# A change to a kernel

A Trainium2 kernel in Tile for eight cores. Each change is traced through the code before it is run; then its result is given, and at the end why.

## The inputs

From the reference program:

~~~python
D_MODEL = 1024
BATCH = 1
SEQ = 1024
DEPTH = 2
N_MEM = 256
D_MAIN = D_MODEL
N_POOL_GROUPS = 4
POOL_WINDOWS = (2, 4, 8, 16)
POOL_GROUP = D_MAIN // N_POOL_GROUPS
FOX_HEADS = 16
FOX_HEAD_DIM = D_MAIN // FOX_HEADS
MEM_HEADS = 4
MEM_HEAD_DIM = 128
D_MEM = MEM_HEADS * MEM_HEAD_DIM
D_MIX = D_MAIN + D_MEM
D_IN = 2 * D_MIX
N_A = DEPTH // 2
N_B = DEPTH - N_A
Q_BLOCK = 128
ALPHA = (2 * DEPTH) ** 0.25
BETA = (8 * DEPTH) ** -0.25
LN_EPS = 1e-5
kernel_name = "yoco_pool_fox_memory_deepnorm"
_drawn_inputs = setup_float32
def setup_float32(seed: int = 0) -> dict:
    key = jax.random.key(0)
    ks = jax.random.split(key, 12)
    x = jax.random.normal(ks[0], (BATCH, SEQ, D_MODEL), jnp.float32)
    mem = jax.random.normal(ks[1], (BATCH, N_MEM, D_MODEL), jnp.float32)
    w_in = jax.random.normal(ks[2], (DEPTH, D_MODEL, D_IN), jnp.float32) * D_MODEL ** -0.5
    w_mem_kv = jax.random.normal(ks[3], (DEPTH, D_MODEL, 2 * D_MEM), jnp.float32) * D_MODEL ** -0.5
    w_out = jax.random.normal(ks[4], (DEPTH, D_MIX, D_MODEL), jnp.float32) * (D_MIX ** -0.5 * BETA)
    ln_g = 1.0 + 0.02 * jax.random.normal(ks[5], (DEPTH, D_MODEL), jnp.float32)
    ln_b = 0.02 * jax.random.normal(ks[6], (DEPTH, D_MODEL), jnp.float32)
    pool_w = jax.random.normal(ks[7], (N_A, N_POOL_GROUPS, POOL_GROUP, POOL_GROUP), jnp.float32) * POOL_GROUP ** -0.5
    pool_scale = 1.0 + 0.1 * jax.random.normal(ks[8], (N_A, D_MAIN), jnp.float32)
    w_kv_shared = jax.random.normal(ks[9], (D_MODEL, 2 * D_MAIN + FOX_HEADS), jnp.float32) * D_MODEL ** -0.5
    b_forget = jax.random.uniform(ks[10], (FOX_HEADS,), jnp.float32, 1.0, 5.0)
    return {"x": x, "mem": mem, "w_in": w_in, "w_mem_kv": w_mem_kv, "w_out": w_out,
            "ln_g": ln_g, "ln_b": ln_b, "pool_w": pool_w, "pool_scale": pool_scale,
            "w_kv_shared": w_kv_shared, "b_forget": b_forget}
def setup_float32(seed=0):
    import zlib
    import numpy as np
    out = dict(_drawn_inputs(seed))
    spreads = {}
    factors = {'mem': 3.305,
     'w_mem_kv': 3.125,
     'pool_scale': 4.015,
     'b_forget': 22.04,
     'w_kv_shared': 3.273}
    for name, (base, spread) in spreads.items():
        noise = np.random.default_rng([zlib.crc32(name.encode()), seed]).standard_normal(out[name].shape)
        drawn = base * np.exp(spread * noise) if base else spread * noise
        out[name] = __import__('jax').numpy.asarray(drawn.astype(out[name].dtype))
    for name, factor in factors.items():
        out[name] = (out[name] * factor).astype(out[name].dtype)
    return out
def setup_inputs():
    return {k: jnp.asarray(v).astype(jnp.bfloat16) for k, v in setup_float32(0).items()}
~~~

## The kernel

This version passes the check below. Parts that the changes do not touch are left out, as marked.

~~~python
import ml_dtypes
import numpy as np
import concourse.bass as bass
from concourse import mybir
bf = mybir.dt.bfloat16
f32 = mybir.dt.float32
f32r = mybir.dt.float32r
ALU = mybir.AluOpType
ACT = mybir.ActivationFunctionType
AX = mybir.AxisListType
D = 1024
ALPHA = 4.0 ** 0.25
EPS = 1e-5
NEG = -1e30
MEM_SCALE = 128.0 ** -0.5
# ... lines 16 to 33 left out
def _pair_table():
    p = np.arange(128)[:, None]
    q = np.arange(128)[None, :]
    same, other = (p == q).astype(np.float32), (np.abs(p - q) == 64).astype(np.float32)
    t = np.concatenate([0.5 * (same + other), 0.5 * (same - other)], axis=1)
    return t.astype(ml_dtypes.bfloat16)
def kernel(tc, ins, outs):
    nc = tc.nc
    bands_d = nc.inline_tensor(_band_table(), name="bands")
    pair_d = nc.inline_tensor(_pair_table(), name="pairs")
# ... lines 44 to 50 stand in the diff
    ):
        _body(tc, nc, ins, outs, bands_d, pair_d, P, W, PT, PA, PB)
class Plan:
# ... lines 54 to 111 stand in the diff
    rmem1 = P.tile([128, 2, 4, 64], bf, name="rmem1")
    og = [[P.tile([128, 8, 256], bf, name=f"og{a}{i}") for i in range(2)] for a in range(2)]
    def wcols(src, off, n):
        return src[:, bass.ds(off, n)].rearrange("(c p) n -> p c n", p=128)
    def load(eng, name, src, off, n, tag=None):
        t = P.tile([128, 8, n], bf, name=name, tag=tag or name)
        eng.dma_start(out=t[:], in_=wcols(src, off, n))
# ... lines 119 to 126 left out
    w_mk, w_mv, w_qm, w_gm = [None] * 2, [None] * 2, [None] * 2, [None] * 2
    w_u = load(ACTE, "w_u", w_in[0], g * 256, 256)
    xT = P.tile([128, 8, 512], bf, name="xT")
# ... lines 130 to 133 left out
    w_qm[0] = load(SP, "w_qm0", w_in[0], 1024 + g * 128, 128)
    xh = P.tile([16, 1024], bf, name="xh")
    POOL.dma_start(out=xh[:], in_=x[0, bass.ds(r * 496, 16), :])
    band = P.tile([128, 288], bf, name="band")
    POOL.dma_start(out=band[:], in_=bands_d[bass.ds(pid, 1), :, :].rearrange("o p n -> (o p) n"))
# ... lines 139 to 144 left out
    w_gm[0] = load(SP, "w_gm0", w_in[0], 2560 + g * 128, 128)
    w_mv[0] = load(SP, "w_mv0", w_mkv[0], 512 + g * 128, 128)
    ones = P.tile([128, 128], f32, name="ones")
# ... lines 148 to 158 left out
    ident = P.tile([128, 128], bf, name="ident")
    POOL.tensor_copy(ident[:], identf[:])
    vecs = P.tile([32, 128], bf, name="vecs")
    POOL.memset(vecs[:], 0.0)
    POOL.dma_start(out=vecs[0:8, :], in_=ins["ln_g"][0].rearrange("(c p) -> c p", p=128))
    POOL.dma_start(out=vecs[8:16, :], in_=ins["ln_b"][0].rearrange("(c p) -> c p", p=128))
    POOL.dma_start(
        out=vecs[16:18, :], in_=ins["pool_scale"][0, bass.ds(g * 256, 256)].rearrange("(c p) -> c p", p=128)
# ... lines 167 to 172 stand in the diff
    a_hi = float(ml_dtypes.bfloat16(ALPHA))
    a_lo = float(ml_dtypes.bfloat16(ALPHA - a_hi))
    POOL.tensor_scalar(a_id[:, 0, :], identf[:], a_hi, None, ALU.mult)
    POOL.tensor_scalar(a_id[:, 1, :], identf[:], a_lo, None, ALU.mult)
    def load_wout(l, groups):
        t = P.tile([128, 12, 1024], bf, name=f"w_out{l}")
        src = w_out[l].rearrange("(c p) n -> p c n", p=128)
        for eng, a, b in groups:
            eng.dma_start(out=t[:, a:b, :], in_=src[:, a:b, :])
# ... lines 182 to 192 stand in the diff
            s = cc.sems[sems[key]]
            inc = cc.remote_dma_broadcast_einops(out, in_, remote_sem=s, **kw)
            return lambda: cc.wait_inc(s, inc, acquire=[out])
        v_aug = P.tile([128, 8, 2, 65], bf, name="v_aug")
        POOL.memset(v_aug[:, :, :, 64:65], 2.0)
# ... lines 198 to 201 left out
        for t in range(4):
            DVE.memset(q_aug[t][64:128, :, :], 0.0)
            DVE.memset(q_aug[t][64:68, :, :], 1.0)
# ... lines 205 to 212 stand in the diff
            return PA.tile([128, 512], dt, name=name, tag="a")
        def warm(n):
            ps = pa("ps_warm")
            for _ in range(n):
                PE.matmul(ps[:], lhsT=zeros[:, 0:128], rhs=zeros[:], start=True, stop=True)
# ... lines 218 to 224 stand in the diff
            o = P.tile([128, 512], bf, name=name, tag=tag)
            DVE.scalar_tensor_tensor(o[:], t[:], 1.0, ps, ALU.add, ALU.mult)
            return o
        def mem_k(l):
            mkT = P.tile([128, 256], f32r, name=f"mkT{l}", tag="mkT")
            ps = pa("ps_mk")
# ... lines 231 to 234 left out
        def mem_v(l):
            mv = P.tile([128, 2, 128], bf, name=f"mv{l}", tag="mv")
# ... lines 237 to 245 left out
        def mem_q(l, rhs):
# ... lines 247 to 249 left out
            qT = P.tile([128, 512], f32r, name=f"qmT{l}", tag="qmT")
# ... lines 251 to 257 left out
        def mem_scores(qT, mkT, halves=(0, 1)):
            out = []
            for i in halves:
                S = pb("ps_ms")
                nm = W.tile([128, 2], f32, name="nm", tag="nm")
                sm = W.tile([128, 2], f32, name="sm", tag="sm")
                p = W.tile([128, 2, 256], bf, name="pm", tag="pm")
                for b in range(2):
                    o = (2 * i + b) * 128
                    PE.matmul(S[:, b * 256 : b * 256 + 256], lhsT=qT[:, o : o + 128], rhs=mkT[:], start=True, stop=True)
                DVE.tensor_reduce(
                    nm[:], S[:, 0:512].rearrange("p (b n) -> p b n", b=2), axis=AX.X, op=ALU.max, negate=True
                )
                POOL.tensor_scalar(nm[:], nm[:], MEM_SCALE, None, ALU.mult)
                for b in range(2):
                    ACTE.activation(
                        p[:, b, :], S[:, b * 256 : b * 256 + 256], ACT.Exp, bias=nm[:, b : b + 1],
                        scale=MEM_SCALE, accum_out=sm[:, b : b + 1],
                    )
                out.append((p, sm))
            return out
# ... lines 279 to 301 left out
        ps = pa("ps_zh")
# ... lines 303 to 319 left out
        qT = mem_q(0, xcol0)
        pmT = P.tile([128, 2, 512], bf, name="pmT")
        for j in range(2):
            ps = pa("ps_pm")
            js = slice(j * 128, (j + 1) * 128)
            for b in range(4):
# ... lines 326 to 331 left out
                if b == 0:
                    for c in range(8):
                        PE.matmul(
                            head, lhsT=w_u[:, c, js], rhs=zh[:, c, :], start=False, stop=(c == 7),
                            skip_group_check=True,
                        )
                else:
                    PE.matmul(
                        head, lhsT=u[:, b - 1, js], rhs=band[:, 256:272], start=False, stop=True,
                        skip_group_check=True,
                    )
            (DVE.tensor_copy if j else ACTE.copy)(pmT[:, j, :], ps[:])
        ps = pa("ps_vec", bf)
        PE.transpose(ps[:, 0:32], vecs[:], ident[0:32, 0:32])
        vecT = P.tile([128, 32], f32, name="vecT")
        DVE.tensor_copy(vecT[:, 0:16], ps[:, 0:16])
# ... lines 348 to 373 stand in the diff
        POOL.dma_start(out=wo0[:, 8:12, :], in_=src[:, 8:12, :])
        gate = mem_gate(0, xcol0)
        mem_norm(p)
        mv = mem_v(0)
        zps = [pb(f"ps_z{n}") for n in range(2)]
# ... lines 379 to 387 stand in the diff
        POOL.dma_start(out=w_vf[:, :, 0:128], in_=wcols(kv, 1024 + pid * 128, 128))
        with nc.allow_non_contiguous_dma(reason="two forget columns"):
            POOL.dma_start(out=w_vf[:, :, 128:130], in_=wcols(kv, 2048 + pid * 2, 2))
        w_k = load(POOL, "w_k", kv, pid * 128, 128)
        bfg_b = P.tile([128, 2], bf, name="bfg_b")
# ... lines 393 to 407 stand in the diff
            for i in range(4):
                out0(8 + i, n, from_half(rmem0, i, slice(None)))
            DVE.bn_stats(st[:, n, :], zps[n][:, 0:512])
        warm(9)
        mvr = W.tile([128, 2], f32, name="mvar0", tag="mvar")
        DVE.bn_aggr(mvr[:], st[:].rearrange("p a b -> p (a b)"))
        rs = W.tile([128, 1], f32, name="rs0", tag="rs")
# ... lines 415 to 446 stand in the diff
        def held_load(name, src, off, tag=None):
            t = P.tile([128, 8, 128], bf, name=name, tag=tag or name)
            POOL.tensor_copy(t[0:1, 0, 0:1], xg[0][0:1, 0, 0, 0:1])
            SP.dma_start(out=t[:], in_=wcols(src, off, 128))
            return t
        w_q = held_load("w_q", w_in[1], pid * 128)
        w_g1 = held_load("w_g1", w_in[1], 1536 + pid * 128)
        w_qm[1] = held_load("w_qm1", w_in[1], 1024 + g * 128, tag="w_qm0")
        w_mk[1] = held_load("w_mk1", w_mkv[1], g * 128, tag="w_mk0")
        w_gm[1] = held_load("w_gm1", w_in[1], 2560 + g * 128, tag="w_gm0")
        w_mv[1] = held_load("w_mv1", w_mkv[1], 512 + g * 128, tag="w_mv0")
        pairf = P.tile([128, 2, 128], f32, name="pairf")
# ... lines 459 to 468 left out
        def xrhs(a, c):
            return xg[c // 2][:, 4 * a : 4 * a + 4, c % 2, :]
# ... lines 471 to 506 left out
        pair = P.tile([128, 2, 128], bf, name="pair")
        lnB = P.tile([128, 2, 512], bf, name="lnB")
        wo1 = P.tile([128, 12, 1024], bf, name="w_out1", tag="w_out0")
        xmem = lambda c: xg[c // 2][:, bass.ds(r * 4, 4), c % 2, :]
        T = {}
        hold = lambda: dict(id=-1, eng="PE", end=0.0, readers=[])
        hk, hv = [hold(), hold()], [hold(), hold()]
        plan = Plan({"a": [None, None, hk[0], hk[1]], "b": hv})
        add = plan.add
# ... lines 516 to 544 left out
        def e_rows():
# ... lines 546 to 552 left out
            src = w_out[1].rearrange("(c p) n -> p c n", p=128)
# ... lines 554 to 562 left out
        f1 = add("ACT", 1.55, e_ln, [f0])
        f3 = add("DVE", 0.3, e_lf, [f1])
        f4 = add("PE", 0.35, e_pc, [f3], takes="a")
        f5 = add("DVE", 0.9, e_c3, reads=[f4])
        rows = add("SP", 3.4, e_rows, [f5])
        pair_in = add("NET", 2.5, lambda: None, [rows])
        wo1_in = add("NET", 9.0, lambda: None, [pair_in])
# ... lines 570 to 596 stand in the diff
                        (ACTE.copy if t else DVE.tensor_copy)(
# ... lines 598 to 620 stand in the diff
                PE.matmul(ps[:, 0:256], lhsT=w_mk[1][:, c, :], rhs=memT[:, c, :], start=(c == 0), stop=(c == 7))
        def e_mv():
            T["mv"] = ps = pa("ps_mv")
            for j in range(2):
                for c in range(8):
                    PE.matmul(
# ... lines 627 to 637 stand in the diff
        for i in range(2):
            d = {}
            def e_s(i=i, d=d):
                d["S"] = pb("ps_ms")
# ... lines 642 to 646 left out
            def e_x(d=d):
# ... lines 648 to 651 left out
            def e_n(d=d):
                POOL.tensor_scalar(d["nm"][:], d["nm"][:], MEM_SCALE, None, ALU.mult)
            def e_e(i=i, d=d):
                d["sm"] = W.tile([128, 2], f32, name="sm", tag="sm")
                d["p"] = T["p"][i] = W.tile([128, 2, 256], bf, name="pm", tag="pm")
                for b in range(2):
                    ACTE.activation(
                        d["p"][:, b, :], d["S"][:, b * 256 : b * 256 + 256], ACT.Exp, bias=d["nm"][:, b : b + 1],
                        scale=MEM_SCALE, accum_out=d["sm"][:, b : b + 1],
# ... lines 661 to 675 stand in the diff
            for j in range(2):
                for b in range(4):
                    PE.transpose(
                        T["mt"][j][:, b * 128 : (b + 1) * 128], T["p"][b // 2][:, b % 2, j * 128 : (j + 1) * 128], ident[:]
                    )
        def e_my():
            T["my"] = ps = pa("ps_my")
            for j in range(2):
                PE.matmul(ps[:], lhsT=mv[:, j, :], rhs=pmT[:, j, :], start=(j == 0), stop=(j == 1))
        def e_sendmem():
# ... lines 686 to 702 stand in the diff
            qt, i = b // 2, b % 2
            for h in range(2):
                d = {}
                def e_s(b=b, qt=qt, i=i, h=h, d=d):
                    n = (b + 1) * 128
                    S = d["S"] = pb("ps_s")
                    lq = q_aug[qt][:, h, i * 128 : (i + 1) * 128]
                    for o in range(0, b * 128, 512):
                        e = min(o + 512, b * 128)
                        PE.matmul(S[:, o:e], lhsT=lq, rhs=k_aug[:, h, o:e], start=True, stop=True)
                    PE.matmul(S[:, n - 128 : n], lhsT=lq, rhs=k_aug[:, h, n - 128 : n], start=True, stop=False)
                    PE.matmul(S[:, n - 128 : n], lhsT=ident[:], rhs=mask_s[:], start=False, stop=True)
                def e_x(b=b, qt=qt, i=i, h=h, d=d):
# ... lines 716 to 723 stand in the diff
        for qt in range(4):
            def e_m(qt=qt):
                pm = T["pm", qt] = pa("ps_m")
                for h in range(2):
                    for i in range(2):
                        o = h * 256 + i * 128
                        PE.matmul(
                            pm[64:65, o : o + 128], lhsT=negm[qt][:, h, i : i + 1], rhs=ident[:], start=True, stop=True
# ... lines 732 to 739 stand in the diff
                def e_st(qt=qt, kb=kb, lo=lo):
                    st = T["st", qt, kb] = PA.tile([128, 2, 256], f32, name="ps_st", tag="a")
                    for h in range(2):
                        PE.matmul(
                            st[:, h, lo:256], lhsT=k_aug[:, h, kb * 128 : (kb + 1) * 128],
                            rhs=q_aug[qt][:, h, lo:256], start=True, stop=True,
                        )
                def e_ex(qt=qt, kb=kb, lo=lo):
                    pt = pts[qt, kb] = PT.tile([128, 2, 256], bf, name="pt")
                    ACTE.activation(pt[:, :, lo:256], T["st", qt, kb][:, :, lo:256], ACT.Exp, scale=0.125)
                def e_af(qt=qt, kb=kb, lo=lo):
                    pt = pts[qt, kb]
                    POOL.affine_select(
# ... lines 753 to 762 stand in the diff
                def e_pv(b=b, qt=qt, kbs=kbs):
                    o = T["o", b] = pa("ps_o")
                    i = b % 2
                    for h in range(2):
                        for kb in kbs:
                            PE.matmul(
                                o[:, h * 65 : h * 65 + 65], lhsT=pts[qt, kb][:, h, i * 128 : (i + 1) * 128],
                                rhs=v_aug[:, kb, h, :], start=(kb == kbs[0]), stop=(kb == kbs[-1]),
                            )
                def e_y(b=b):
# ... lines 773 to 779 stand in the diff
                    PE.transpose(T["yt", b][:, 0:128], T["yb", b][:].rearrange("p h d -> p (h d)"), ident[:])
                def e_o(b=b):
                    bs = slice((b % 4) * 128, (b % 4 + 1) * 128)
                    DVE.tensor_tensor(
# ... lines 784 to 793 stand in the diff
            for n in range(2):
                PE.matmul(
                    zt1[a][64 * n : 64 * n + 64, 0:512], lhsT=lhsT, rhs=wo1[:, i, n * 512 : (n + 1) * 512],
                    start=False, stop=(i == 7), skip_group_check=True,
                )
        def e_send(a):
            got_main1[a] = exchange(f"main1{a}", rmain1[a][:], smain1[a][:], rearrange="R p S f -> S p R f")
# ... lines 801 to 806 stand in the diff
                    PE.matmul(
                        zt[o, (c % 4) * 128 : (c % 4 + 1) * 128], lhsT=x1o[:, a, c, :],
                        rhs=ident[:], start=False, stop=False, skip_group_check=True,
                    )
            else:
                for i in range(4):
                    z_mm(a, rmem1[:, a, i, :], 8 + i)
        def e_main(a, i0):
            for i in range(i0, i0 + 4):
# ... lines 816 to 827 stand in the diff
            st = W.tile([128, 6], f32, name="st1", tag="st1")
            DVE.bn_stats(st[:], zt[:, 0:512])
            mvr = ln[a] = W.tile([128, 2], f32, name="mvar1", tag="mvar")
# ... lines 831 to 863 stand in the diff
                o = n * 512 + i * 256
                SP.dma_start(
# ... lines 866 to 881 stand in the diff
        e_main(1, 4)
# ... lines 883 to 890 stand in the diff
~~~

## The check

Each version is built for the chip and then run in the instruction-level simulator with its race detector on. The run must end, and the outputs must be finite and agree with the reference within bounds. A version can fail by a data race, a semaphore race, a deadlock, NaN or inf, wrong values, a read of memory that it has not written, or a refusal by the build. The simulator fills memory that was never written with NaN and refuses most reads of bytes that still belong to an earlier tile. Tile gives a tile its slot at its first write; tiles of one tag take their slots in the order in which the code first writes them, while other ready work may be reordered; a deadlock over slots is found when the kernel is built. The race detector takes semaphore waits and drains, with what follows from them, as order. Queue order serves between TensorE's matmuls and transposes, except in the row-tile case below; on another engine it does not order a compute instruction's write after an earlier compute instruction's read, whatever the distance. It also counts as data races, when nothing orders them, two engines on one PSUM bank and 32-partition quadrant, reads included; two matmuls from different row tiles of one tiling mode into one bank and quadrant; and two Pool instructions in which different Q7 cores both read or both write the same 16 partitions, the cores being counted from each operand's start partition. A wait on an engine's compute instruction covers its earlier compute instructions. Most reads of SBUF or PSUM bytes last written under another tensor's name are refused, padding included.

## Change 1, to the kernel above

~~~diff
--- before.py
+++ after.py
@@ -44,7 +44,7 @@
     with (
         tc.sbuf_pool(name="const", bufs=1) as P,
         tc.sbuf_pool(name="work", bufs=2) as W,
-        tc.sbuf_pool(name="pt", bufs=16) as PT,
+        tc.sbuf_pool(name="pt", bufs=20) as PT,
         tc.psum_pool(name="psa", bufs=4) as PA,
         tc.psum_pool(name="psb", bufs=2) as PB,
         tc.manual_schedule(),
@@ -54,58 +54,94 @@
     HOP = 0.15
     def __init__(self, rings):
         self.tasks = []
-        self.rings = {k: list(v) for k, v in rings.items()}
-    def add(self, eng, dur, emit, deps=(), rank=0.0, takes=(), reads=()):
+        self.rings = rings
+    def add(self, eng, dur, emit, deps=(), tail=0.0, takes=(), reads=()):
         t = dict(
             id=len(self.tasks), eng=eng, dur=dur, emit=emit, deps=[d for d in deps if d is not None],
-            rank=rank, takes=list(takes), readers=[], end=None,
+            tail=tail, takes=list(takes), readers=[], end=None,
         )
         for r in reads:
             r["readers"].append(t)
             t["deps"].append(r)
         self.tasks.append(t)
         return t
-    def run(self):
-        free, order, left = {}, [], list(self.tasks)
-        while left:
+    def gap(self, d, t):
+        return self.HOP if d["eng"] != t["eng"] else 0.0 if t["eng"] == "PE" else 0.06
+    def levels(self):
+        level = {}
+        for t in reversed(self.tasks):
+            level[t["id"]] = level.get(t["id"], t["tail"]) + t["dur"]
+            for d in t["deps"]:
+                if d["id"] >= 0:
+                    level[d["id"]] = max(level.get(d["id"], d["tail"]), level[t["id"]] + self.gap(d, t))
+        return level
+    def trial(self, rank):
+        for t in self.tasks:
+            t["end"] = None
+        rings = {k: list(v) for k, v in self.rings.items()}
+        free, order, cost = {}, [], 0.0
+        ready, waiting = [], []
+        for t in self.tasks:
+            t["left"] = sum(d["end"] is None for d in t["deps"])
+            (waiting if t["left"] else ready).append(t)
+        users = {}
+        for t in waiting:
+            for d in t["deps"]:
+                if d["end"] is None:
+                    users.setdefault(d["id"], []).append(t)
+        while ready:
             best = None
-            for t in left:
-                if any(d["end"] is None for d in t["deps"]):
-                    continue
+            for t in ready:
                 at = free.get(t["eng"], 0.0)
                 for d in t["deps"]:
-                    at = max(at, d["end"] + (0.07 if d["eng"] == t["eng"] != "PE" else 0.0 if d["eng"] == t["eng"] else self.HOP))
-                ok, used = True, {}
+                    at = max(at, d["end"] + self.gap(d, t))
+                used, ok = {}, True
                 for k in t["takes"]:
-                    held = self.rings[k][used.get(k, 0)]
+                    held = rings[k][used.get(k, 0)]
                     used[k] = used.get(k, 0) + 1
-                    if held is None:
-                        continue
-                    if any(x["end"] is None for x in held["readers"]):
-                        ok = False
-                        break
-                    at = max([at] + [x["end"] + self.HOP for x in held["readers"]])
+                    for x in held["readers"] if held else ():
+                        if x["end"] is None:
+                            ok = False
+                        else:
+                            at = max(at, x["end"] + self.HOP)
                 if ok:
-                    key = (max(at - 0.12, free.get(t["eng"], 0.0)), t["rank"], t["id"])
+                    key = (max(at - 0.12, free.get(t["eng"], 0.0)), -rank[t["id"]])
                     if best is None or key < best[0]:
                         best = (key, at, t)
-            assert best is not None, "no task can start"
+            if best is None:
+                return None, order
             _, at, t = best
             t["end"] = at + t["dur"]
-            free[t["eng"]] = t["end"]
+            cost = max(cost, t["end"] + t["tail"])
+            if t["eng"] != "NET":
+                free[t["eng"]] = t["end"]
             for k in t["takes"]:
-                self.rings[k].pop(0)
-                self.rings[k].append(t)
+                rings[k].pop(0)
+                rings[k].append(t)
             order.append((at, t))
-            left.remove(t)
-        for _, t in order:
+            ready.remove(t)
+            for u in users.get(t["id"], ()):
+                u["left"] -= 1
+                if u["left"] == 0:
+                    ready.append(u)
+        return (cost if len(order) == len(self.tasks) else None), order
+    def run(self, trials=80):
+        level = self.levels()
+        rng = np.random.default_rng(0)
+        best = None
+        for i in range(trials):
+            noise = 1.0 + (0.0 if i == 0 else 0.25) * rng.standard_normal(len(self.tasks))
+            cost, order = self.trial({t["id"]: level[t["id"]] * noise[t["id"]] for t in self.tasks})
+            if cost is not None and (best is None or cost < best[0]):
+                best = (cost, order)
+        for _, t in best[1]:
             t["emit"]()
-        return order
+        return best
 def _body(tc, nc, ins, outs, bands_d, pair_d, P, W, PT, PA, PB):
     x, mem = ins["x"], ins["mem"]
     w_in, w_mkv, w_out, kv = ins["w_in"], ins["w_mem_kv"], ins["w_out"], ins["w_kv_shared"]
     PE, DVE, ACTE, POOL, SP = nc.tensor, nc.vector, nc.scalar, nc.gpsimd, nc.sync
-    rmain0 = P.tile([128, 8, 2, 128], bf, name="rmain0")
+    rmain0 = [P.tile([128, 8, 128], bf, name=f"rmain0{j}") for j in range(2)]
     rmem0 = P.tile([128, 8, 128], bf, name="rmem0")
     xg = [P.tile([128, 8, 2, 128], bf, name=f"xg{i}") for i in range(4)]
     rmain1 = [P.tile([128, 8, 64], bf, name=f"rmain1{a}") for a in range(2)]
@@ -167,6 +203,9 @@
     )
     mask_s = P.tile([128, 128], bf, name="mask_s")
     POOL.tensor_scalar(mask_s[:], tri[:], -NEG, NEG, ALU.mult, ALU.add)
+    epsr = P.tile([128, 2], f32, name="epsr")
+    POOL.memset(epsr[:, 0:1], 0.0)
+    POOL.memset(epsr[:, 1:2], EPS / 128)
     mhalf = P.tile([128, 1], f32, name="mhalf")
     POOL.memset(mhalf[:], -0.5)
     a_id = P.tile([128, 2, 128], bf, name="a_id")
@@ -182,11 +221,11 @@
         return t
     wo0 = load_wout(0, [(SP, 0, 2), (SP, 2, 4), (SP, 4, 6), (SP, 6, 8)])
     sems = {
-        k: i for i, k in enumerate("main0 mem0 ag0 ag1 ag2 ag3 mem1 main10 main11 out00 out01 out10 out11".split())
+        k: i for i, k in enumerate("main00 main01 mem0 ag0 ag1 ag2 ag3 mem1 main10 main11 out00 out01 out10 out11".split())
     }
     with tc.collective(
         replica_groups=[list(range(8))],
-        shared_outs=[rmain0[:], rmem0[:], rmem1[:], *(t[:] for t in (*xg, *rmain1, *og[0], *og[1]))],
+        shared_outs=[rmem0[:], rmem1[:], *(t[:] for t in (*rmain0, *xg, *rmain1, *og[0], *og[1]))],
         sems=len(sems),
     ) as cc:
         def exchange(key, out, in_, tile=None, **kw):
@@ -205,8 +244,9 @@
             DVE.memset(q_aug[t][64:65, :, :], 0.0)
         smem0 = P.tile([128, 8, 128], bf, name="smem0")
         DVE.memset(smem0[:], 0.0)
-        smain0 = P.tile([128, 8, 2, 128], bf, name="smain0")
-        DVE.memset(smain0[:], 0.0)
+        smain0 = [P.tile([128, 8, 128], bf, name=f"smain0{j}") for j in range(2)]
+        for j in range(2):
+            DVE.memset(smain0[j][:], 0.0)
         pre = P.tile([128, 2, 8], f32, name="pre")
         POOL.memset(pre[:, :, 0:1], 0.0)
         def pa(name, dt=f32):
@@ -218,7 +258,7 @@
         def pb(name):
             return PB.tile([128, 1024], f32, name=name, tag="b")
         def gate_tanh(ps):
-            t = W.tile([128, 512], bf, name="gate_t", tag="gate_t")
+            t = W.tile([128, 512], bf, name="gate_t", tag="gate_t", bufs=3)
             ACTE.activation(t[:], ps, ACT.Tanh, scale=0.5)
             return t
         def gate_mul(t, ps, name, tag):
@@ -348,26 +388,26 @@
         DVE.tensor_scalar(vecT[:, 16:18], ps[:, 16:18], 0.5, None, ALU.mult)
         psc = vecT[:, 16:18]
         mkT = mem_k(0)
-        gate0, p = [], []
+        got_main0 = []
         for j in range(2):
             ps = pa("ps_g")
             for c in range(8):
                 PE.matmul(
                     ps[:], lhsT=w_g[:, c, j * 128 : (j + 1) * 128], rhs=xT[:, c, :], start=(c == 0), stop=(c == 7)
                 )
-            gate0.append(gate_mul(gate_tanh(ps[:]), ps[:], f"gate0_{j}", f"gt{j}"))
-            p += mem_scores(qT, mkT, (j,))
-        for j in range(2):
+            gate0 = gate_mul(gate_tanh(ps[:]), ps[:], f"gate0_{j}", f"gt{j}")
+            if j == 0:
+                p = mem_scores(qT, mkT)
             ps = pa("ps_mix")
             for i in range(2):
                 PE.matmul(
                     ps[:], lhsT=pw[:, i, j * 128 : (j + 1) * 128], rhs=pmT[:, i, :], start=(i == 0), stop=(i == 1)
                 )
             DVE.scalar_tensor_tensor(
-                smain0[:, bass.ds(r * 4, 4), j, :], ps[:].rearrange("p (s f) -> p s f", s=4), psc[:, j : j + 1],
-                gate0[j][:].rearrange("p (s f) -> p s f", s=4), ALU.mult, ALU.mult,
+                smain0[j][:, bass.ds(r * 4, 4), :], ps[:].rearrange("p (s f) -> p s f", s=4), psc[:, j : j + 1],
+                gate0[:].rearrange("p (s f) -> p s f", s=4), ALU.mult, ALU.mult,
             )
-        got_main0 = exchange("main0", rmain0[:], smain0[:], rearrange="R p S j f -> S p R j f")
+            got_main0.append(exchange(f"main0{j}", rmain0[j][:], smain0[j][:], rearrange="R p S f -> S p R f"))
         def from_half(buf, gg, *rest):
             return buf[(slice(None), bass.ds(r * 4 + gg, 1), *rest)].rearrange("p a f -> p (a f)")
         src = w_out[0].rearrange("(c p) n -> p c n", p=128)
@@ -379,9 +419,14 @@
         for c in range(8):
             for s in range(2):
                 PE.matmul(
-                    zps[c // 4][:, c % 4 * 128 : (c % 4 + 1) * 128], lhsT=xT[:, c, bass.ds(g * 128, 128)],
-                    rhs=a_id[:, s, :], start=(c % 4 == 0 and s == 0), stop=False, skip_group_check=True,
-                )
+                    zps[c % 2][:, c // 2 * 128 : (c // 2 + 1) * 128], lhsT=xT[:, c, bass.ds(g * 128, 128)],
+                    rhs=a_id[:, s, :], start=(c < 2 and s == 0), stop=False, skip_group_check=True,
+                )
+        def out0(i, n, lhsT):
+            PE.matmul(
+                zps[n][:, 0:512], lhsT=lhsT, rhs=wo0[:, i, :].rearrange("p (c n k) -> p n c k", n=2, k=128)[:, n],
+                start=False, stop=(i == 11), skip_group_check=True,
+            )
         mem_out(0, p, mv, gate, smem0[:, bass.ds(r * 4, 4), :])
         got_mem0 = exchange("mem0", rmem0[:], smem0[:], rearrange="R p S f -> S p R f")
         w_vf = P.tile([128, 8, 130], bf, name="w_vf")
@@ -393,15 +438,11 @@
         POOL.dma_start(
             out=bfg_b[:], in_=ins["b_forget"][bass.ds(pid * 2, 2)].unsqueeze(0).to_broadcast([128, 2])
         )
-        def out0(i, n, lhsT):
-            PE.matmul(
-                zps[n][:, 0:512], lhsT=lhsT, rhs=wo0[:, i, n * 512 : (n + 1) * 512], start=False, stop=(i == 11),
-                skip_group_check=True,
-            )
-        got_main0()
-        for i in range(8):
-            for n in range(2):
-                out0(i, n, from_half(rmain0, i // 2, i % 2, slice(None)))
+        for j in range(2):
+            got_main0[j]()
+            for gg in range(4):
+                for n in range(2):
+                    out0(2 * gg + j, n, from_half(rmain0[j], gg, slice(None)))
         got_mem0()
         st = W.tile([128, 2, 6], f32, name="st0", tag="st")
         for n in range(2):
@@ -415,32 +456,36 @@
         DVE.tensor_scalar(rs[:], mvr[:, 1:2], EPS, None, ALU.add)
         POOL.tensor_tensor(rs[:], rs[:], mhalf[:], ALU.pow)
         nmr = W.tile([128, 1], f32, name="nmr0", tag="nmr")
-        DVE.scalar_tensor_tensor(nmr[:], mvr[:, 0:1], -1.0, rs[:], ALU.mult, ALU.mult)
-        xn = [P.tile([128, 256], bf, name=f"xn{i}") for i in range(4)]
+        DVE.tensor_scalar(nmr[:], mvr[:, 0:1], -1.0, None, ALU.mult)
+        POOL.tensor_tensor(nmr[:], nmr[:], rs[:], ALU.mult)
+        xn = [P.tile([128, 128], bf, name=f"xn{c}") for c in range(8)]
         x1T = [P.tile([128, 2, 128], bf, name=f"x1T{i}") for i in range(4)]
-        order = (0, 2, 1, 3)
+        order = (0, 1, 2, 3)
+        got_ag = {}
+        def norm0(c):
+            src = zps[c % 2][:, c // 2 * 128 : (c // 2 + 1) * 128]
+            if c % 2 == 0:
+                DVE.tensor_scalar(xn[c][:], src, mvr[:, 0:1], rs[:], ALU.subtract, ALU.mult)
+            else:
+                ACTE.activation(xn[c][:], src, ACT.Identity, bias=nmr[:], scale=rs[:])
+        def flip0(c):
+            ps = pa("ps_x1", bf)
+            PE.transpose(ps[:, 0:128], xn[c][:], ident[:])
+            out = x1T[c // 2][:, c % 2, :]
+            if c % 2 == 0:
+                DVE.tensor_scalar(out, ps[:, 0:128], vecT[:, c : c + 1], vecT[:, 8 + c : 9 + c], ALU.mult, ALU.add)
+            else:
+                ACTE.activation(
+                    out, ps[:, 0:128], ACT.Identity, bias=vecT[:, 8 + c : 9 + c], scale=vecT[:, c : c + 1]
+                )
+        norm0(0)
+        norm0(1)
         for i in order:
-            src = zps[i // 2][:, i % 2 * 256 : (i % 2 + 1) * 256]
-            if i < 2:
-                DVE.tensor_scalar(xn[i][:], src, rs[:], nmr[:], ALU.mult, ALU.add)
-            else:
-                ACTE.activation(xn[i][:], src, ACT.Identity, bias=nmr[:], scale=rs[:])
-        got_ag = {}
-        for i in order:
-            ps = pa("ps_x1", bf)
-            for j in range(2):
-                PE.transpose(ps[:, j * 128 : (j + 1) * 128], xn[i][:, j * 128 : (j + 1) * 128], ident[:])
-            for j in range(2):
-                c = 2 * i + j
-                src = ps[:, j * 128 : (j + 1) * 128]
-                if i < 2:
-                    DVE.tensor_scalar(
-                        x1T[i][:, j, :], src, vecT[:, c : c + 1], vecT[:, 8 + c : 9 + c], ALU.mult, ALU.add
-                    )
-                else:
-                    ACTE.activation(
-                        x1T[i][:, j, :], src, ACT.Identity, bias=vecT[:, 8 + c : 9 + c], scale=vecT[:, c : c + 1]
-                    )
+            if i < 3:
+                norm0(2 * i + 2)
+                norm0(2 * i + 3)
+            flip0(2 * i)
+            flip0(2 * i + 1)
             got_ag[i] = exchange(f"ag{i}", xg[i][:], x1T[i][:], repeat="R p c f -> S p R c f")
         for i in order:
             got_ag[i]()
@@ -570,27 +615,29 @@
         def e_k(eng, t, h):
             eng(k_aug[0:64, h, t * 512 : (t + 1) * 512], psk[t][h * 64 : h * 64 + 64, :])
         kev = [
-            add("DVE", 0.6, lambda h=h: e_k(DVE.tensor_copy, 0, h), rank=0.1, reads=[hk[0]]) for h in range(2)
-        ] + [add("ACT", 0.48, lambda h=h: e_k(ACTE.copy, 1, h), rank=0.1, reads=[hk[1]]) for h in range(2)]
+            add("DVE", 0.6, lambda h=h: e_k(DVE.tensor_copy, 0, h), reads=[hk[0]]) for h in range(2)
+        ] + [add("ACT", 0.48, lambda h=h: e_k(ACTE.copy, 1, h), reads=[hk[1]]) for h in range(2)]
         def e_v():
             for ps, b0, nb in vsets:
                 ACTE.copy(
                     v_aug[:, b0 : b0 + nb, :, 0:64],
                     ps.rearrange("p (b n) -> p b n", n=130)[:, :, 0:128].rearrange("p b (h d) -> p b h d", h=2),
                 )
-        vev = add("ACT", 1.0, e_v, rank=0.2, reads=hv)
-        def proj(key, w, rhs, rank):
+        vev = add("ACT", 1.0, e_v, reads=hv)
+        def proj(key, w, rhs):
             def e(half):
                 if half == 0:
                     T[key] = pa(f"ps_{key}")
                 for c in corder[4 * half : 4 * half + 4]:
                     PE.matmul(T[key][:], lhsT=w()[:, c, :], rhs=rhs(c), start=(c == corder[0]), stop=(c == corder[-1]))
-            a = add("PE", 1.05, lambda: e(0), rank=rank, takes="a")
-            b = add("PE", 1.05, lambda: e(1), rank=rank - 0.01, reads=[a])
+            a = add("PE", 1.05, lambda: e(0), takes="a")
+            b = add("PE", 1.05, lambda: e(1), reads=[a])
             return a, b
+        e0 = P.tile([1, 1], f32, name="e0")
+        table = add("ACT", 1.4, lambda: ACTE.activation(e0[:], ones[0:1, 0:1], ACT.Exp), [f1, vev, *kev])
         qev = [[], [], [], []]
         for t in range(2):
-            a, b = proj(f"q{t}", lambda: w_q, lambda c, t=t: xrhs(t, c), -1.0 + 0.2 * t)
+            a, b = proj(f"q{t}", lambda: w_q, lambda c, t=t: xrhs(t, c))
             for i in range(2):
                 for h in range(2):
                     def e(t=t, i=i, h=h):
@@ -598,23 +645,23 @@
                             q_aug[2 * t + i][0:64, h, :], T[f"q{t}"][h * 64 : h * 64 + 64, i * 256 : (i + 1) * 256]
                         )
                     qev[2 * t + i].append(
-                        add("ACT" if t else "DVE", 0.3, e, [b], rank=0.05 + 0.1 * (2 * t + i), reads=[a])
-                    )
-        def gate_tasks(key, w, rhs, rank, tag):
-            a, b = proj(key, w, rhs, rank)
+                        add("ACT" if t else "DVE", 0.3, e, [b], reads=[a])
+                    )
+        def gate_tasks(key, w, rhs, tag):
+            a, b = proj(key, w, rhs)
             def e_t():
                 T[key + "t"] = gate_tanh(T[key][:])
             def e_m():
                 T[key + "g"] = gate_mul(T[key + "t"], T[key][:], f"gate_{key}", tag)
-            t = add("ACT", 0.5, e_t, [b], rank=rank, reads=[a])
-            return add("DVE", 0.62, e_m, [t], rank=rank, reads=[a])
-        g1 = [gate_tasks(f"g1{t}", lambda: w_g1, lambda c, t=t: xrhs(t, c), 1.3 + 1.1 * t, f"gt{t}") for t in range(2)]
-        gm = gate_tasks("gm", lambda: w_gm[1], xmem, 1.6, "gtm")
-        a, b = proj("qm", lambda: w_qm[1], xmem, 1.2)
+            t = add("ACT", 0.5, e_t, [b, table], reads=[a])
+            return add("DVE", 0.62, e_m, [t], reads=[a])
+        g1 = [gate_tasks(f"g1{t}", lambda: w_g1, lambda c, t=t: xrhs(t, c), f"gt{t}") for t in range(2)]
+        gm = gate_tasks("gm", lambda: w_gm[1], xmem, "gtm")
+        a, b = proj("qm", lambda: w_qm[1], xmem)
         qmT = P.tile([128, 512], f32r, name="qmT1", tag="qmT")
         mkT = P.tile([128, 256], f32r, name="mkT1", tag="mkT")
         mv = P.tile([128, 2, 128], bf, name="mv1", tag="mv")
-        qmev = add("DVE", 0.6, lambda: DVE.tensor_copy(qmT[:], T["qm"][:]), [b], rank=1.2, reads=[a])
+        qmev = add("ACT", 0.5, lambda: ACTE.copy(qmT[:], T["qm"][:]), [b], reads=[a])
         def e_mk():
             T["mk"] = ps = pa("ps_mk")
             for c in range(8):
@@ -627,11 +674,11 @@
                         ps[:, j * 128 : (j + 1) * 128], lhsT=memT[:, c, j * 128 : (j + 1) * 128],
                         rhs=w_mv[1][:, c, :], start=(c == 0), stop=(c == 7),
                     )
-        a = add("PE", 1.05, e_mk, rank=1.1, takes="a")
-        mkev = add("ACT", 0.3, lambda: ACTE.copy(mkT[:], T["mk"][:, 0:256]), rank=1.1, reads=[a])
-        a = add("PE", 1.05, e_mv, rank=1.7, takes="a")
+        a = add("PE", 1.05, e_mk, takes="a")
+        mkev = add("ACT", 0.3, lambda: ACTE.copy(mkT[:], T["mk"][:, 0:256]), reads=[a])
+        a = add("PE", 1.05, e_mv, takes="a")
         mvev = add(
-            "ACT", 0.3, lambda: ACTE.copy(mv[:].rearrange("p j d -> p (j d)"), T["mv"][:, 0:256]), rank=1.7, reads=[a]
+            "ACT", 0.3, lambda: ACTE.copy(mv[:].rearrange("p j d -> p (j d)"), T["mv"][:, 0:256]), reads=[a]
         )
         norm = []
         T["p"] = [None, None]
@@ -661,15 +708,17 @@
                     )
             def e_r(d=d):
                 DVE.reciprocal(d["sm"][:], d["sm"][:])
+            def e_q(d=d):
                 for b in range(2):
-                    DVE.tensor_scalar(
+                    POOL.tensor_scalar(
                         d["p"][:, b, :], d["p"][:, b, :], d["sm"][:, b : b + 1], 0.5, ALU.mult, ALU.mult
                     )
-            a = add("PE", 0.3, e_s, [qmev, mkev], rank=1.4, takes="b")
-            b = add("DVE", 0.6, e_x, rank=1.4, reads=[a])
-            c = add("POOL", 0.2, e_n, [b], rank=1.4)
-            b = add("ACT", 0.95, e_e, [c], rank=1.4, reads=[a])
-            norm.append(add("DVE", 0.65, e_r, [b], rank=1.8))
+            a = add("PE", 0.3, e_s, [qmev, mkev], takes="b")
+            b = add("DVE", 0.6, e_x, reads=[a])
+            c = add("POOL", 0.2, e_n, [b])
+            b = add("ACT", 0.95, e_e, [c, table], reads=[a])
+            b = add("DVE", 0.1, e_r, [b])
+            norm.append(add("POOL", 0.8, e_q, [b]))
         pmT = P.tile([128, 2, 512], bf, name="pmT1", tag="pmTm")
         def e_mt():
             T["mt"] = [pa(f"ps_mt{j}", bf) for j in range(2)]
@@ -686,17 +735,17 @@
             T["got_mem1"] = exchange(
                 "mem1", rmem1[:].rearrange("p r g f -> p (r g) f"), smem1[:], rearrange="R p S f -> S p R f"
             )
-        a = add("PE", 0.6, e_mt, norm, rank=1.85, takes="aa")
-        b = add("DVE", 0.35, lambda: DVE.tensor_copy(pmT[:, 0, :], T["mt"][0][:]), rank=1.85, reads=[a])
-        c = add("ACT", 0.48, lambda: ACTE.copy(pmT[:, 1, :], T["mt"][1][:]), rank=1.85, reads=[a])
+        a = add("PE", 0.6, e_mt, norm, takes="aa")
+        b = add("DVE", 0.35, lambda: DVE.tensor_copy(pmT[:, 0, :], T["mt"][0][:]), reads=[a])
+        c = add("ACT", 0.48, lambda: ACTE.copy(pmT[:, 1, :], T["mt"][1][:]), reads=[a])
         a["readers"] = [b, c]
-        a = add("PE", 0.55, e_my, [b, c, mvev], rank=1.85, takes="a")
+        a = add("PE", 0.55, e_my, [b, c, mvev], takes="a")
         b = add(
             "DVE", 0.6,
             lambda: DVE.tensor_tensor(smem1[:].rearrange("p s f -> p (s f)"), T["my"][:], T["gmg"][:], ALU.mult),
-            [gm], rank=1.85, reads=[a],
+            [gm], reads=[a],
         )
-        sendmem = add("POOL", 0.1, e_sendmem, [b], rank=1.85)
+        sendmem = add("POOL", 0.1, e_sendmem, [b])
         memhere = add("NET", 1.3, lambda: T["got_mem1"](), [sendmem])
         smax = [[], [], [], []]
         for b in range(8):
@@ -716,8 +765,8 @@
                     DVE.tensor_reduce(
                         negm[qt][:, h, i : i + 1], d["S"][:, 0 : (b + 1) * 128], axis=AX.X, op=ALU.max, negate=True
                     )
-                a = add("PE", 0.066 * (b + 2), e_s, [rows, *qev[qt], *kev], rank=qt, takes="b")
-                smax[qt].append(add("DVE", 0.1 + 0.134 * (b + 1), e_x, rank=qt, reads=[a]))
+                a = add("PE", 0.066 * (b + 2), e_s, [rows, *qev[qt], *kev], takes="b")
+                smax[qt].append(add("DVE", 0.1 + 0.134 * (b + 1), e_x, reads=[a]))
         def kb_order(qt):
             return [2 * qt + 1, 2 * qt] + list(range(2 * qt))
         pts, yt_done, last_st = {}, [], None
@@ -732,8 +781,8 @@
                         )
             def e_mc(qt=qt):
                 ACTE.copy(q_aug[qt][64:65, :, :], T["pm", qt][64:65, :].rearrange("p (h q) -> p h q", h=2))
-            a = add("PE", 0.3, e_m, smax[qt], rank=qt + 0.1, takes="a")
-            mrow = add("ACT", 0.5, e_mc, rank=qt + 0.1, reads=[a])
+            a = add("PE", 0.3, e_m, smax[qt], takes="a")
+            mrow = add("ACT", 0.5, e_mc, reads=[a])
             ready = {}
             for kb in kb_order(qt):
                 lo = 128 if kb == 2 * qt + 1 else 0
@@ -753,10 +802,10 @@
                         out=pt[:, :, lo : lo + 128], in_=pt[:, :, lo : lo + 128], pattern=[[0, 2], [1, 128]],
                         base=0, channel_multiplier=-1, compare_op=ALU.is_ge, fill=0.0,
                     )
-                a = add("PE", 0.14 if lo else 0.27, e_st, [mrow], rank=qt + 0.2, takes="a")
-                b = add("ACT", 0.28 if lo else 0.5, e_ex, rank=qt + 0.2, reads=[a])
+                a = add("PE", 0.14 if lo else 0.27, e_st, [mrow], takes="a")
+                b = add("ACT", 0.28 if lo else 0.5, e_ex, reads=[a])
                 if kb >= 2 * qt:
-                    b = add("POOL", 0.4, e_af, [b], rank=qt + 0.2)
+                    b = add("POOL", 0.4, e_af, [b])
                 ready[kb] = b
             for b in (2 * qt, 2 * qt + 1):
                 kbs = [k for k in kb_order(qt) if k <= b]
@@ -773,7 +822,7 @@
                     o3 = T["o", b][:, 0:130].rearrange("p (h d) -> p h d", h=2)
                     rc = W.tile([128, 2], f32, name="rc", tag="rc")
                     DVE.reciprocal(rc[:], o3[:, :, 64])
-                    yb = T["yb", b] = W.tile([128, 2, 64], bf, name="yb", tag="yb")
+                    yb = T["yb", b] = P.tile([128, 2, 64], bf, name=f"yb{b}")
                     DVE.tensor_tensor(yb[:], o3[:, :, 0:64], rc[:].unsqueeze(2).to_broadcast([128, 2, 64]), ALU.mult)
                 def e_t(b=b):
                     T["yt", b] = pa("ps_yt", bf)
@@ -784,10 +833,10 @@
                         smain1[b // 4][:].rearrange("p s f -> p (s f)")[:, bs], T["yt", b][:, 0:128],
                         T[f"g1{b // 4}g"][:, bs], ALU.mult,
                     )
-                a = add("PE", 0.08 * len(kbs), e_pv, [vev, *(ready[k] for k in kbs)], rank=qt + 0.3, takes="a")
-                y = add("DVE", 0.45, e_y, rank=qt + 0.3, reads=[a])
-                a = add("PE", 0.07, e_t, [y], rank=qt + 0.3, takes="a")
-                yt_done.append(add("DVE", 0.15, e_o, [g1[b // 4]], rank=qt + 0.3, reads=[a]))
+                a = add("PE", 0.08 * len(kbs), e_pv, [vev, *(ready[k] for k in kbs)], takes="a")
+                y = add("DVE", 0.45, e_y, reads=[a])
+                a = add("PE", 0.07, e_t, [y], takes="a")
+                yt_done.append(add("DVE", 0.15, e_o, [g1[b // 4]], reads=[a]))
         got_main1, zt1 = {}, {}
         all_s = [t for q in smax for t in q]
         def z_mm(a, lhsT, i):
@@ -801,6 +850,7 @@
         def e_prep(a, part):
             if part == 0:
                 zt = zt1[a] = pb(f"ps_z1{a}")
+                PE.matmul(zt[:, 512:514], lhsT=ones[:], rhs=epsr[:], start=True, stop=False, skip_group_check=True)
                 PE.matmul(zt[:, 0:512], lhsT=zeros[:, 0:128], rhs=zeros[:], start=True, stop=False, skip_group_check=True)
                 for c in range(8):
                     o = slice(64 * (c // 4), 64 * (c // 4) + 64)
@@ -816,12 +866,14 @@
                 z_mm(a, rmain1[a][:, i, :], i)
         prep, sends, zdone = [], [], []
         for a in range(2):
-            p0 = add("PE", 0.8, lambda a=a: e_prep(a, 0), all_s, rank=2.4 + a, takes="b")
-            prep.append(add("PE", 1.05, lambda a=a: e_prep(a, 1), [p0, memhere, wo1_in], rank=2.4 + a, reads=[p0]))
-            sends.append(add("POOL", 0.1, lambda a=a: e_send(a), yt_done[4 * a : 4 * a + 4], rank=1.5 + a))
+            p0 = add("PE", 0.8, lambda a=a: e_prep(a, 0), all_s, takes="b")
+            prep.append(add("PE", 1.05, lambda a=a: e_prep(a, 1), [p0, memhere, wo1_in], reads=[p0]))
+            sends.append(
+                add("POOL", 0.1, lambda a=a: e_send(a), yt_done[4 * a : 4 * a + 4], tail=a * 15.0)
+            )
         here = add("NET", 1.3, lambda: got_main1[0](), [sends[0]])
-        m0 = add("PE", 1.05, lambda: e_main(0, 0), [prep[0], here], rank=2.5)
-        m1 = add("PE", 1.05, lambda: e_main(0, 4), [m0], rank=2.5)
+        m0 = add("PE", 1.05, lambda: e_main(0, 0), [prep[0], here])
+        m1 = add("PE", 1.05, lambda: e_main(0, 4), [m0])
         s3s, ln, outs_a = {}, {}, {}
         def f_stats(a):
             zt = zt1[a]
@@ -831,33 +883,30 @@
             DVE.bn_aggr(mvr[:], st[:])
         def f_pair(a):
             zt, mvr = zt1[a], ln[a]
-            PE.matmul(zt[:, 512:514], lhsT=pairf[:, 0, :], rhs=mvr[:], start=True, stop=True)
+            PE.matmul(zt[:, 512:514], lhsT=pairf[:, 0, :], rhs=mvr[:], start=False, stop=True, skip_group_check=True)
             PE.matmul(zt[:, 514:516], lhsT=pairf[:, 1, :], rhs=mvr[:], start=True, stop=True, skip_group_check=True)
         def f_var(a):
             s3 = s3s[a] = W.tile([128, 4], f32, name="s3", tag="s3")
             DVE.tensor_copy(s3[:], zt1[a][:, 512:516])
-            rs = ln[a] = W.tile([128, 2], f32, name="rs1", tag="rs1")
-            DVE.scalar_tensor_tensor(rs[:, 0:1], s3[:, 2:3], s3[:, 2:3], s3[:, 1:2], ALU.mult, ALU.add)
-            DVE.tensor_scalar(rs[:, 0:1], rs[:, 0:1], EPS, None, ALU.add)
+            rs = ln[a] = W.tile([128, 1], f32, name="rs1", tag="rs1")
+            DVE.scalar_tensor_tensor(rs[:], s3[:, 2:3], s3[:, 2:3], s3[:, 1:2], ALU.mult, ALU.add)
         def f_rs(a):
-            rs = ln[a]
-            POOL.tensor_tensor(rs[:, 0:1], rs[:, 0:1], mhalf[:], ALU.pow)
-            DVE.scalar_tensor_tensor(rs[:, 1:2], s3s[a][:, 0:1], -1.0, rs[:, 0:1], ALU.mult, ALU.mult)
+            POOL.tensor_tensor(ln[a][:], ln[a][:], mhalf[:], ALU.pow)
         def f_xn(a, i):
-            if i == 0:
+            if a not in outs_a:
                 outs_a[a] = (
                     [W.tile([128, 256], bf, name=f"hb{j}", tag=f"hb{j}") for j in range(2)],
                     [W.tile([128, 256], bf, name=f"o1{j}", tag=f"o1{j}") for j in range(2)],
                 )
-            rs = ln[a]
-            ACTE.activation(
-                outs_a[a][0][i][:], zt1[a][:, i * 256 : (i + 1) * 256], ACT.Identity, bias=rs[:, 1:2], scale=rs[:, 0:1]
+            cs = slice(i * 256, (i + 1) * 256)
+            DVE.scalar_tensor_tensor(
+                outs_a[a][0][i][:], zt1[a][:, cs], s3s[a][:, 0:1], lnB[:, 0, cs], ALU.subtract, ALU.mult
             )
         def f_out(a, i):
             hb, o1 = outs_a[a][0][i], outs_a[a][1][i]
-            cs = slice(i * 256, (i + 1) * 256)
-            DVE.tensor_tensor(o1[:], hb[:], lnB[:, 0, cs], ALU.mult)
-            DVE.tensor_tensor(o1[:], o1[:], lnB[:, 1, cs], ALU.add)
+            DVE.scalar_tensor_tensor(
+                o1[:], hb[:], ln[a][:], lnB[:, 1, i * 256 : (i + 1) * 256], ALU.mult, ALU.add
+            )
         def f_send(a, i):
             exchange(f"out{a}{i}", og[a][i][:], outs_a[a][1][i][:], repeat="R p f -> S p R f")()
             for n in range(2):
@@ -866,16 +915,17 @@
                     out=outs[0][0, a * 512 : (a + 1) * 512, o : o + 256].rearrange("(s t) d -> t s d", s=8),
                     in_=og[a][i][64 * n : 64 * n + 64, :, :],
                 )
-        pairf_t = add("DVE", 0.2, lambda: DVE.tensor_copy(pairf[:], pair[:]), [wo1_in], rank=2.0)
-        t = add("DVE", 0.85, lambda: f_stats(0), [m1], rank=2.6)
-        t = add("PE", 0.35, lambda: f_pair(0), [t, pairf_t], rank=2.6)
-        t = add("DVE", 0.35, lambda: f_var(0), [t], rank=2.6)
-        t = add("POOL", 0.9, lambda: f_rs(0), [t], rank=2.6)
+        pairf_t = add("DVE", 0.2, lambda: DVE.tensor_copy(pairf[:], pair[:]), [wo1_in])
+        t = add("DVE", 0.85, lambda: f_stats(0), [m1])
+        t = add("PE", 0.35, lambda: f_pair(0), [t, pairf_t])
+        t1 = add("DVE", 0.35, lambda: f_var(0), [t])
+        t = add("POOL", 0.7, lambda: f_rs(0), [t1])
         for i in range(2):
-            t2 = add("ACT", 0.4, lambda i=i: f_xn(0, i), [t], rank=2.6)
-            t3 = add("DVE", 0.5, lambda i=i: f_out(0, i), [t2], rank=2.6)
-            add("POOL", 0.1, lambda i=i: f_send(0, i), [t3], rank=2.6)
+            t2 = add("DVE", 0.35, lambda i=i: f_xn(0, i), [t1])
+            add("DVE", 0.35, lambda i=i: f_out(0, i), [t, t2], tail=13.0)
         plan.run()
+        for i in range(2):
+            f_send(0, i)
         got_main1[1]()
         warm(5)
         e_main(1, 0)
@@ -883,8 +933,9 @@
         f_stats(1)
         f_pair(1)
         f_var(1)
+        for i in range(2):
+            f_xn(1, i)
         f_rs(1)
         for i in range(2):
-            f_xn(1, i)
             f_out(1, i)
             f_send(1, i)
~~~

### Trace

1. The hunks, in order.
   - The `pt` pool goes from 16 to 20 slots.
   - `Plan` is rewritten: ranks become path levels, 80 trials are run, and NET tasks no longer serialise.
   - `rmain0` and `smain0` become two tiles each, with semaphore keys `main00` and `main01`.
   - `epsr` [128,2] f32 is new.
   - `gate_t` gets `bufs=3`.
   - The layer-0 gate and mix loops are merged, with one exchange per j.
   - `zps` columns are split by chunk parity, and `out0` is permuted to match.
   - Layer-0 normalisation works per chunk (`xn` as 8 tiles, `norm0`, `flip0`).
   - The `table` task and `e0` are new, `e_q` moves to POOL, and `qmev` moves to ACT.
   - `yb` moves to eight `P` tiles.
   - EPS enters through a matmul into `zt[:, 512:514]`.
   - Layer-1 normalisation is reordered on DVE, and `f_send(0, i)` moves after `plan.run()`.

2. Space. `pt` adds 4×1024 B. `yb` goes from 2×256 B to 8×256 B, `gate_t` adds 1024 B, and `xn` is unchanged (4×512 B = 8×256 B). The growth is near 6.6 KiB; some declarations are left out, so the total cannot be formed. PSUM pools are unchanged: four one-bank tiles and two two-bank tiles, 8 banks.

3. Split exchange. `smain0[j]` is [128,8,128] under "R p S f -> S p R f", the form of `mem0`. DVE zeroes it whole, then writes `bass.ds(r * 4, 4)`. Keys `main00` and `main01` are distinct entries in `sems`, and the collective's size is `len(sems)`, so the count follows. Do two exchanges share one wait? No: each closure captures its own `s` and `inc`, because `exchange` is a function call. `got_main0[j]()` precedes the reads of `rmain0[j]`. Closed.

4. Merged loop. PE issues ps_g0, both score pairs, ps_mix0, ps_g1, ps_mix1. `p` is set at j=0 and used later by `mem_norm(p)`. Each `ps_g` is read by `gate_mul` before the mix is emitted, so no slot wait points to later code. `gate0` is consumed in the same trip. Closed.

5. `zps` mapping. For c=0 and s=0, `zps[0]` columns 0:128 get start. For c=1 and s=0, `zps[1]` gets start. For c=2, columns 128:256 of `zps[0]` have no start: the bits there were cleared by c=0's start over the whole 2 KiB bank, so s=0 overwrites and s=1 adds. The Trainium skill's PSUM page allows this for disjoint columns. For c=7, `zps[1]` columns 384:512 follow the same rule.
   `out0` takes weight column c'·256 + n·128 + k to `zps[n]` column c'·128 + k, which is chunk 2c'+n. The residual puts chunk c at `zps[c % 2]`, c//2, and `norm0` reads the same place. Contraction: `2 * gg + j` with `rmain0[j]` at gg equals the old `i // 2`, `i % 2`. The last writes are i=8..11 with stop at 11. The rhs [128,4,128] against a 512-wide output has the shape that `xrhs` gives to `proj`. Closed.

6. Layer-0 norm. Even chunks compute (z − mean)·rs on DVE. Odd chunks compute z·rs + nmr on ACT, with nmr = −mean·rs from DVE then POOL. The operands of that POOL product are SBUF [128,1] f32, and its cores work on their own partitions. DVE reads `zps[0]` and ACT reads `zps[1]`: different banks. `flip0(c)` uses gain c and bias 8+c. `x1T[i]` has both halves written before its exchange. The sequence 0..7 covers every chunk. Closed.

7. Planner mechanics. Can counts in `left` drift when a dependency appears twice? `users` then holds the task twice and it is decremented twice, so it balances. Holds have id −1 and end 0.0 and never count. Rings are copied per trial, and `emit` runs only for the best order. A trial that stalls returns None and is dropped. Tasks are appended after their dependencies, so each reader's emission follows its writers.

8. Slots under a freer order. Noise can emit tasks far apart, so every rotating tag needs checking.
   - `pt`: 2+4+6+8 = 20 tiles, 20 slots.
   - `gate_t`: three layer-1 gates, three slots.
   - `yb`: eight names.
   - `nm`, `sm`, `pm`: two iterations, two slots, with the layer-0 users emitted earlier.
   - `rc`: born and dead inside `e_y`.
   - `hb`, `o1`, `s3`, `rs1`: two uses, two slots.

   None can wait on a later reader. Tag "a": takers run only once the head's readers are chosen, and proj, st, o, yt and mt list their evacuations as readers.

9. Tag "b" needs more care. `p0` takes "b", but its only reader is `prep` part 1; later readers of `zt1` are not listed. Could a third taker reuse `zt1[0]` inside the plan, so that PE waits for a read that needs later PE work? Every causal score is ahead of both `p0` through `all_s`. The memory scores are not in that list.
   If both `p0` come before a memory score, or `p0(0)` comes before both memory scores, prep part 1 needs `memhere`, which needs the scores, so the trial returns None. The shape in doubt is a single `p0(0)` ahead of the last memory score, if `p0(1)` then has to take its slot.
   That requires a memory score to lag the whole causal maximum chain. DVE's maxima alone cost about 2·(0.8+0.134·36) = 11.2 us, and memory scores need only `qmev` and `mkev`. Their level also exceeds that of `p0(0)` by the whole memory chain, roughly 8 us. An order so late should also cost more than its rivals. It remains a residual risk, not the expected schedule.

10. `table`. It waits for `f1`, `vev` and `kev`; gates and memory exponentials wait for it. Could gate projections hold all "a" slots while `table` needs one? `vev` and `kev` read already-held banks, and `f1` itself takes no "a". The construction of `f0` is left out. `e0` is written and never read; its input `ones` is an existing f32 tile whose fill is left out.

11. `e_r` and `e_q`. DVE takes the reciprocal of `sm`, then POOL scales `p` in SBUF with one pointer scalar and one immediate. No PSUM operand is involved, and `norm` now holds the POOL tasks, so the transposes follow. `qmev` on ACT writes f32r from PSUM, as `mkev` does.

12. EPS by matmul. `ones` (f32) against `epsr` gives 0 in column 512 and 128·EPS/128 = EPS in 513, if `ones` holds 1.0 as named. It has start=True in the second bank. The next start, on `zt[:, 0:512]`, is in the first bank, as are all `z_mm` writes. Does anything clear the second bank before `f_pair`? No, so start=False adds mean and var. The following start=True on 514:516 clears bits but not data. `f_var` then gets mean, var+EPS and the half difference, and squares the last. The separate EPS addition is rightly gone.

13. Layer-1 output. `hb` = (z − mean)·g and `o1` = hb·rs + b equals the former formula with a like bf16 rounding. STT has one PSUM tensor input and one SBUF tensor input. `f_xn(0, i)` depends on `t1`, hence on `wo1_in` and `rows`; `f_out` also depends on `t`, the power. For a=1, `f_xn` precedes `f_rs`, which it does not need.

14. Sends. `e_send(1)` is emitted in the plan, before `f_send(0, i)` waits for its exchange, and every core runs the same order. `out00` and `out01` are distinct keys. No cross-core wait precedes the send that it needs.

15. Weighing. No certain fault appears. The riskiest new access is the accumulation onto `zt[:, 512:514]`; it is closed by `start=False` with no other start in that bank before it. The only open possibility is the slot order of step 9, which the levels and costs make unlikely. The forecast is a pass.

Verdict before the run: it passes the check (chance of passing: 82 in 100).

### Result

The version passed the check.

## Why change 1 passed

A near version deadlocked:

~~~text
concourse.bass_interp.DeadlockException: Deadlock detected!
Tile yb_1298 (needed by I-1299, InstTensorTensor from kernel.py::826) is waiting for a slot of tag 'yb' (without tag= or offset=, a tile's tag is its name) of pool 'work' (bufs=2); all of that tag's slots are held by yb_1258, yb_1277.
If the tiles on a line above must be live at the same time, raise bufs= for their tag or give some of them another tag.
Core 0, ins I-1309, InstReciprocal from kernel.py::824 deadlocked waiting for instruction I-1299, InstTensorTensor from kernel.py::826 to start in instruction I-1309
[cut]
~~~

From that version to this one:

~~~diff
--- before.py
+++ after.py
@@ -45,5 +45,5 @@
         tc.sbuf_pool(name="const", bufs=1) as P,
         tc.sbuf_pool(name="work", bufs=2) as W,
-        tc.sbuf_pool(name="pt", bufs=16) as PT,
+        tc.sbuf_pool(name="pt", bufs=20) as PT,
         tc.psum_pool(name="psa", bufs=4) as PA,
         tc.psum_pool(name="psb", bufs=2) as PB,
@@ -259,5 +259,5 @@
             return PB.tile([128, 1024], f32, name=name, tag="b")
         def gate_tanh(ps):
-            t = W.tile([128, 512], bf, name="gate_t", tag="gate_t")
+            t = W.tile([128, 512], bf, name="gate_t", tag="gate_t", bufs=3)
             ACTE.activation(t[:], ps, ACT.Tanh, scale=0.5)
             return t
@@ -823,5 +823,5 @@
                     rc = W.tile([128, 2], f32, name="rc", tag="rc")
                     DVE.reciprocal(rc[:], o3[:, :, 64])
-                    yb = T["yb", b] = W.tile([128, 2, 64], bf, name="yb", tag="yb")
+                    yb = T["yb", b] = P.tile([128, 2, 64], bf, name=f"yb{b}")
                     DVE.tensor_tensor(yb[:], o3[:, :, 0:64], rc[:].unsqueeze(2).to_broadcast([128, 2, 64]), ALU.mult)
                 def e_t(b=b):
~~~

The weak place is a tile that one planned task writes and a later one reads while other takers of its tag may be emitted between. `e_y` writes `yb`; its reader is the transpose in `e_t`, a separate PE task. The planner models slots only for tags "a" and "b", and the 80 trials, noisy in all but the first, may put several `e_y` before the first `e_t`.

In the near version `yb` came from `W`, `bufs=2`. The message shows `yb_1298` waiting while `yb_1258` and `yb_1277` hold both slots, and a DVE reciprocal, I-1309, waiting for I-1299 to start. Likely the transpose that would free a slot stood, in PE's order, behind work needing something later on DVE; the message does not name that reader.

Here `yb = T["yb", b] = P.tile([128, 2, 64], bf, name=f"yb{b}")` gives each of the eight blocks its own tile, so no order makes one wait for another. `bufs=20` covers the 2+4+6+8 `pt` tiles and `bufs=3` the three layer-1 gates in the same way; no run shows those two failing alone (not run). The rule comes from the message: tiles of one tag live at once need that many slots.

On a chip. No chip run of this version is shown, and a pass in the simulator leaves that open.

The trace in hindsight. The forecast was right. Step 8 decided it: it counted 20 `pt` tiles against 20 slots, three gates against three, and eight names for `yb`, the tag in the near version's message.

Step 10 is true in "It waits for `f1`, `vev` and `kev`; gates and memory exponentials wait for it". The causal `e_ex` tasks do not list `table`, but `table` takes no slot, so no slot wait follows from that.

Step 9's doubt over a single `p0` ahead of the last memory score rested on estimated costs; the build found no slot cycle in the chosen order, which settles it for this order. Steps 10 and 12 rested on the fill of `ones`, left out. The pass shows that the fill did no harm there; in step 12 a wrong fill would change only the EPS term.

To carry over. When a planner in the kernel may reorder emission but models only some slot rings, count for every other rotating tag how many tiles can be live between writer task and reader task, and compare with its `bufs`.
